# A change to a kernel

A Trainium2 kernel in raw Bass. Each change is traced through the code before it is run; then its result is given, and at the end why.

## The inputs

From the reference program:

~~~python
D_MODEL = 1024
BATCH = 1
SEQ = 1024
DEPTH = 1
DEC_BATCH = 8
DEC_SEQ = 8
PAST_LEN = 2048
PAGE_SIZE = 128
HEAD_DIM = 64
A_WIDTH = D_MODEL // 2
N_HEADS_A = A_WIDTH // HEAD_DIM
IDX_HEADS = 4
IDX_DIM = 64
IDX_SCALE = (IDX_HEADS * IDX_DIM) ** -0.5
ATT_SCALE = HEAD_DIM ** -0.5
TOPK_MAX = 256
Q_BLOCK = 128
REL_BUCKETS = 32
REL_MAX_DIST = 128
HEAD_B = 64
B_WIDTH = D_MODEL // 2
N_HEADS_B = B_WIDTH // HEAD_B
D_DECAY = 64
D_AAA = 64
D_GATE = 128
GN_EPS = 64e-5
D_FF = 4 * D_MODEL
RMS_EPS = 1e-6
RWKV_SPLIT = (B_WIDTH, D_DECAY, B_WIDTH, B_WIDTH, D_AAA, D_GATE)
RWKV_COLS = 3 * B_WIDTH + D_DECAY + D_AAA + D_GATE
RWKV_OFF = 3 * A_WIDTH + IDX_HEADS * IDX_DIM + IDX_DIM + IDX_HEADS
SPLIT_SIZES = (A_WIDTH, A_WIDTH, A_WIDTH, IDX_HEADS * IDX_DIM, IDX_DIM, IDX_HEADS, RWKV_COLS, D_MODEL, D_MODEL)
N_COLS = RWKV_OFF + RWKV_COLS + 2 * D_MODEL
kernel_name = 'hybrid_dsa_rwkv7_gated_step'
~~~

The reference program's inputs, by name, type and shape:

~~~text
x_prompt: float32 [1, 1024, 1024]
x_sample: float32 [8, 8, 1024]
cache_k: float32 [160, 128, 8, 64]
cache_v: float32 [160, 128, 8, 64]
cache_idx_k: float32 [160, 128, 64]
state_wkv: float32 [8, 8, 64, 64]
state_shift: float32 [8, 1024]
page_table: int32 [8, 16]
rel_bias: float32 [32, 8]
norm_mix: float32 [1024]
w_in: float32 [1024, 5700]
rwkv_mu: float32 [1792]
rwkv_w0: float32 [512]
rwkv_w2: float32 [64, 512]
rwkv_a0: float32 [512]
rwkv_a2: float32 [64, 512]
rwkv_g2: float32 [128, 512]
rwkv_k_k: float32 [512]
rwkv_k_a: float32 [512]
rwkv_r_k: float32 [8, 64]
rwkv_ln_w: float32 [512]
rwkv_ln_b: float32 [512]
w_branch_a: float32 [512, 1024]
w_branch_b: float32 [512, 1024]
w_out: float32 [1024, 1024]
norm_mlp: float32 [1024]
w_mlp_in: float32 [1024, 4096]
w_mlp_out: float32 [4096, 1024]
norm_final: float32 [1024]
~~~

## The kernel

This version passes the check below. Parts that the changes do not touch are left out, as marked.

~~~python
import itertools
from contextlib import ExitStack
import concourse.bass as bass
import numpy as np
from concourse import mybir
F32 = mybir.dt.float32
BF16 = mybir.dt.bfloat16
I32 = mybir.dt.int32
ALU = mybir.AluOpType
ACT = mybir.ActivationFunctionType
AX = mybir.AxisListType
ds = bass.ds
D = 1024
KO = D // 128
TP = 1024
NB, ST = 8, 8
TS = NB * ST
NT = TP + TS
NTX = NT + NB
PAST, PAGE = 2048, 128
NPG = PAST // PAGE
HA, DH = 8, 64
HP = HA // 2
# ... lines 24 to 31 left out
B_QI, B_KI, B_R, B_RK, B_RV, B_LO, B_GD, B_Q, B_K, B_V, NBLK = 0, 2, 3, 7, 11, 15, 16, 17, 21, 25, 29
CH = [(0, 384), (384, 384), (768, 320)]
CHX = [(0, 384), (384, 384), (768, 328)]
class Prog:
# ... lines 36 to 43 left out
    def sb(self, name, shape, dt=F32, stack=None):
        return (stack or self.stack).enter_context(self.nc.sbuf_tensor(self._name(name), shape, dt))
    def ps(self, name, shape, stack):
        return stack.enter_context(self.nc.psum_tensor(self._name(name), shape, F32))
    def sem(self, name):
        self.sems.append(self.counts.enter_context(self.nc.semaphore(self._name(name))))
        return self.sems[-1]
# ... lines 51 to 63 left out
        self.eng, self.sem, self.n, self.seen = eng, sem, 0, 0
# ... lines 65 to 78 left out
def constants(nc, p):
    p.ident = p.sb("ident", [128, 128])
    p.ones = p.sb("ones", [128, 128])
# ... lines 82 to 84 left out
    with nc.Block() as block:
        @block.gpsimd
        def _(pool):
            nc.gpsimd.memset(p.ident[:, :], 0.0).then_inc(s, 1)
            nc.gpsimd.memset(p.halves[:, :], 0.0).then_inc(s, 1)
            nc.gpsimd.memset(p.ones[:, :], 1.0).then_inc(s, 1)
# ... lines 91 to 100 left out
def load_x(nc, p, x_prompt, x_sample, state_shift):
    own = ExitStack()
    xn = p.sb("x_rows", [128, 2, D], stack=own)
    ps = p.ps("xT_ps", [128, 2, 2, 512], own)
# ... lines 105 to 110 left out
    with own, nc.Block() as block:
# ... lines 112 to 129 left out
        def _(pe):
            def turn(n, b, rows):
# ... lines 132 to 134 left out
                for k in range(KO):
                    ins = nc.tensor.transpose(ps[:, b, k // 4, (k % 4) * 128:(k % 4) * 128 + rows],
# ... lines 137 to 147 left out
        def evacuate(eng, copy, half):
            def one(n, b, rows):
                eng.wait_ge(turned, n + 1)
                src = ps[:, b, half, :].rearrange("p (k t) -> p k t", k=4)[:, :, 0:rows]
                copy(p.hT[:, half * 4:half * 4 + 4, ds(n * 128, rows)], src).then_inc(moved[half], 1)
# ... lines 153 to 162 left out
def norm_t(nc, p, x, gain, out=None):
    own = ExitStack()
# ... lines 165 to 167 left out
    ps = p.ps("sumsq_ps", [128, 3, 512], own)
# ... lines 169 to 171 left out
    with own, nc.Block() as block:
# ... lines 173 to 180 left out
        def _(act):
# ... lines 182 to 189 left out
            for c, (t0, w) in enumerate(CH):
                act.wait_ge(summed, (c + 1) * KO)
                nc.scalar.activation(rs[:, c, 0:w], ps[:, c, 0:w], ACT.Sqrt, bias=eps[:, 0:1],
                                     scale=1.0 / D).then_inc(rooted, 1)
        @block.tensor
        def _(pe):
            n = 0
            for c, (t0, w) in enumerate(CH):
                for k in range(KO):
                    pe.wait_ge(squared, n + 1)
                    nc.tensor.matmul(ps[:, c, 0:w], p.ones[:, :], sq[:, n % 4, 0:w], start=(k == 0),
# ... lines 201 to 239 left out
def project_score_select(nc, p, w_in, rel_bias, one_hot, idxk_prompt, idxk_sample, cache_idx_k, page_table, shift_prompt,
                         shift_sample, a):
    own = ExitStack()
    def sb(name, shape, dt=F32):
        return p.sb(name, shape, dt, stack=own)
    SLOTS, RING = 4, 4
# ... lines 246 to 250 left out
    pt = sb("page_ids", [1, NB * NPG], I32)
    pages = sb("idx_pages", [128, NB, NPG * 64])
# ... lines 253 to 255 left out
    wd = sb("weighed_dots", [128, 2, NPG * IH * ST])
    sct = sb("scores_T", [128, NPG, TS])
# ... lines 258 to 266 left out
    oh, rb = sb("one_hot", [BUCKETS, NE]), sb("rel_bias_sb", [BUCKETS, HA])
    rbb = sb("rel_bias_wide", [BUCKETS, HA, 128])
    eb = sb("bias_by_distance", [128, HA, NW])
    dif = eb.rearrange("p h m -> p (h m)")[:, 0:NT]
    B = p.ps("first_banks", [128, 8, 512], own)
# ... lines 272 to 276 left out
    S = {n: p.sem("ps_" + n) for n in names}
    w_ready = [p.sem(f"ps_w_in{s}") for s in range(SLOTS)]
    stored = [p.sem(f"ps_stored{s}") for s in range(2)]
    page_in = [[p.sem(f"ps_page_in{b}_{by}") for by in ("sp", "act")] for b in range(NB)]
# ... lines 281 to 292 left out
    BY_ACT = [g for g in range(NPG) if g % 3 == 2]
    BY_SP = [g for g in range(NPG) if g % 3 != 2]
    CHUNK, NEW, ITEM, PASTS, BATCH = 4.9, 46.0, 0.5, 68.0, 1.3
    def load_page(eng, b, g, by):
        page = eng.value_load(pt[0:1, b * NPG + g:b * NPG + g + 1], min_val=0, max_val=cache_idx_k.shape[0] - 1)
        eng.dma_start(pages[:, b, g * 64:g * 64 + 64], cache_idx_k[ds(page, 1), :, :].rearrange("a p d -> (a p) d"))\
            .then_inc(page_in[b][by], 16)
    with own, nc.Block() as block:
        @block.sync
        def _(sp):
            def weights():
                for n, (parts, _, _) in enumerate(blocks):
# ... lines 305 to 307 left out
                    for c0, src in parts:
                        dst = w[:, n % SLOTS, :].rearrange("p (k c) -> p k c", k=KO)[:, :, c0:c0 + src.shape[1]]
                        sp.dma_start(dst, src.rearrange("(k p) c -> p k c", p=128)).then_inc(w_ready[n % SLOTS], 16)
# ... lines 311 to 316 left out
            def once():
                yield -2.0
                sp.dma_start(pt[:, :], page_table.rearrange("b (o g) -> o (b g)", o=1)).then_inc(S["pt_in"], 16)
# ... lines 320 to 340 left out
                sp.wait_ge(S["nb_sub"], 1 + HA)
# ... lines 342 to 344 left out
                for h in range(IH):
                    for e in range(2):
                        src = p.proj[B_QI + h // 2, 64 * (h % 2):64 * (h % 2) + 64, TP:NT]
                        sp.dma_start(qw[64 * e:64 * e + 64, h, :], src).then_inc(S["qw_in"], 16)
                    src = p.proj[B_KI, 64 + h:65 + h, TP:NT].to_broadcast([128, TS])
                    sp.dma_start(qw[:, IH + h, :], src).then_inc(S["qw_in"], 16)
                yield PASTS + 1.0
                mu = a["rwkv_mu"]
                with nc.allow_non_contiguous_dma(reason="one number per channel"):
                    for n, src in enumerate((a["rwkv_w0"], a["rwkv_a0"], a["rwkv_k_k"], a["rwkv_k_a"],
                                             a["rwkv_r_k"].rearrange("h d -> (h d)"), a["rwkv_ln_w"], a["rwkv_ln_b"],
                                             mu[0:512], mu[576:1088], mu[1088:1600])):
                        sp.dma_start(p.vec[:, :, n], src.rearrange("(c p) -> p c", p=128)).then_inc(S["vec_in"], 16)
# ... lines 358 to 387 left out
        def _(pe):
# ... lines 389 to 406 left out
            def bias():
                for n in range(HA):
# ... lines 409 to 459 left out
            def dots_past(b):
# ... lines 461 to 465 left out
                for g in range(NPG):
# ... lines 467 to 471 left out
            def past():
# ... lines 473 to 479 left out
                for q in range(NPG // 4):
# ... lines 481 to 491 left out
        def _(act):
            def keep():
                for n, (_, width, blk) in enumerate(blocks):
                    m_ = n - 5
                    for c, (t0, m) in enumerate(CHX):
# ... lines 497 to 499 left out
                        if n == 0:
                            dst = kw[:, :]
                        elif n < 3:
                            dst = qi[:, n - 1, :]
                        elif n < 5:
                            dst = (low, gd)[n - 3][:, :]
                        else:
                            dst = stage[:, m_ % 2, :]
                            if c == 0 and m_ >= 2:
                                act.wait_ge(stored[m_ % 2], 16 * (m_ // 2))
                        nc.scalar.copy(dst[:, t0:t0 + m], B[0:width, 6 + q % 2, 0:m]).then_inc(S["kept"], 1)
# ... lines 511 to 514 left out
                    act.dma_start(p.proj[blk, 0:width, :], dst).then_inc(sem, 16)
# ... lines 516 to 555 left out
        def _(dve):
# ... lines 557 to 564 left out
            V.tensor_copy(rbb[:, :, :], rb[:, :].rearrange("p (h o) -> p h o", o=1).to_broadcast([BUCKETS, HA, 128]))\
                .then_inc(S["nb_wide"], 1)
            for n in range(HA):
# ... lines 568 to 570 left out
            for g in range(3):
# ... lines 572 to 574 left out
                src = B[0:r, g % 2, 0:a * 128].rearrange("p (a c) -> p a c", a=a)[:, :, 0:68]
                V.tensor_copy(kn[0:r, 4 * g:4 * g + a, :], src).then_inc(S["kw_rows"], 1)
# ... lines 577 to 596 left out
            for b in range(NB):
# ... lines 598 to 604 left out
                wt = qws[:, s, 32:64].rearrange("p (o c) -> p o c", o=1).to_broadcast([128, NPG // 2, 32])
                for e in range(2):
                    V.scalar_tensor_tensor(out=wd[:, s, e * 256:e * 256 + 256].rearrange("p (g c) -> p g c", g=NPG // 2),
                                           in0=B[:, 2 + e, s * 256:s * 256 + 256].rearrange("p (g c) -> p g c", g=NPG // 2),
                                           scalar=0.0, in1=wt, op0=ALU.max, op1=ALU.mult).then_inc(S["weighed"], 1)
                dve.wait_ge(S["weighed"], b * 2 + 2)
                for e in range(2):
                    V.tensor_reduce(sct[:, :, b * ST:b * ST + ST].rearrange("p (g e) t -> p e g t", e=2)[:, e, :, :],
                                    wd[:, s, e * 256:e * 256 + 256].rearrange("p (g h t) -> p g t h", g=NPG // 2, h=IH),
                                    AX.X, ALU.add).then_inc(S["summed"], 1)
            for q in range(NPG // 4):
# ... lines 616 to 672 left out
def rwkv_constants():
# ... lines 674 to 684 left out
    parts = {"tri": np.concatenate([half(strict), half(incl)] * 2, 1),
             "tri_s": np.concatenate([(a * same)[:, :TS] for a in (strict, incl, strict, incl)], 1),
             "lev": np.concatenate([quad(m) for m in lev], 1), "eye32": quad(eye), "eye64": half(eye),
             "lev_s": np.concatenate([m[:, 0:TS] for m in lev[0:3]], 1), "lev0_T": lev[0].T[:, 0:TS].copy()}
    reset = np.ones((128, NT), np.float32)
# ... lines 690 to 698 left out
def rwkv(nc, p, a, wkv_prompt, wkv_sample, const_d):
    own = ExitStack()
    w_in = a["w_in"]
    def sb(name, shape, dt=F32):
        return p.sb(name, shape, dt, stack=own)
# ... lines 704 to 729 left out
    rows = sb("k_b_v_rows", [128, 4, 3, 128])
# ... lines 731 to 749 left out
    B = p.ps("rwkv_banks", [128, 8, 512], own)
    GB, TB, AVB, WXB, EB, SB, YB = 0, 1, 2, 3, 4, 6, 7
# ... lines 752 to 766 left out
    S = {n: p.sem("rw_" + n) for n in (*ROUND, "once_in", "lora_in", "pool", "dve", "h_in", "gate_made",
                                       "gate_kept")}
    gate_w = [p.sem(f"rw_gate_w{b}") for b in range(2)]
    gate_out = [p.sem(f"rw_gate_out{b}") for b in range(2)]
    HS = [slice(64 * h, 64 * h + 64) for h in range(2)]
# ... lines 772 to 779 left out
    with own, nc.Block() as block:
        @block.sync
        def _(sp):
# ... lines 783 to 785 left out
            def load_raw(i):
# ... lines 787 to 791 left out
                for dst, blk, n in ((raw[1], B_RK, "raw_k"), (raw[0], B_R, "raw_r"), (raw[2], B_RV, "raw_v")):
                    sp.dma_start(dst[:, :], p.proj[blk + i]).then_inc(S[n], 16)
            def load_states(i):
                if i:
                    sp.wait_ge(S["out_s"], i * 32)
                for h in range(2):
                    src = a["state_wkv"][:, 2 * i + h, :, :].rearrange("b v k -> v b k")
                    sp.dma_start(sn[:, :, h * 64:h * 64 + 64], src).then_inc(S["state_in"], 16)
# ... lines 800 to 835 left out
        def _(pe):
# ... lines 837 to 875 left out
            def products(i, g):
                if g >= 2:
                    pe.wait_ge(S["a_kept"], i * 8 + 2 * (g - 2) + 2)
                for t in (2 * g, 2 * g + 1):
                    for pair in (CROSS[0:2], CROSS[2:4]):
                        for n, left in enumerate((bt, kt)):
                            for h, e in pair:
                                tok = slice((2 * t + e) * CK, (2 * t + e) * CK + CK)
                                o = (t % 2) * 256 + n * 128
                                ins = MM(B[HS[e], AB[g] + h, o:o + 128].rearrange("p (a c) -> p a c", a=2),
                                         left[HS[h], tok], ar[HS[h], :, tok], start=True, stop=True)
# ... lines 887 to 926 left out
            def turn(i, t):
# ... lines 928 to 930 left out
                for n, src in enumerate((kt[:, tok], bt[:, tok], v[:, tok], ar[:, 0, tok])):
                    ins = nc.tensor.transpose(B[:, TB, n * 128:n * 128 + 128], src, p.ident[:, :])
                ins.then_inc(S["turned"], 1)
            def weigh_values(i, g):
# ... lines 935 to 939 left out
                for j in range(4):
                    t, h = 2 * g + j // 2, j % 2
                    for e in range(2):
                        o = (g % 2) * 256 + j * 64
                        ins = MM(B[HS[e], AVB, o:o + 64], aa[HS[e], 2 * t + h, 2, :], rows[HS[e], t % 4, 2, HS[h]],
                                 start=True, stop=True)
                ins.then_inc(S["av_made"], 1)
            def invert(i, g):
# ... lines 948 to 952 left out
                for j in range(4):
                    for e in range(2):
                        ins = MM(B[HS[e], WXB, j * 128:j * 128 + 128], xw[HS[e], 4 * g + j, :], wa[HS[e], g % 2, j, :],
                                 start=True, stop=True)
                ins.then_inc(S["wx_made"], 1)
            def ends(i, g):
# ... lines 959 to 961 left out
                for t_ in range(2):
                    t = 2 * g + t_
                    for pair in (CROSS[0:2], CROSS[2:4]):
                        def each(kind, left, right, start=True, stop=True):
                            for e, h in pair:
                                o = kind * 128 + t_ * 64
                                ins = MM(B[HS[h], EB + e, o:o + 64], left(e, h), right(e, h), start=start, stop=stop)
                            return ins
                        w_ = lambda e, h: wx[HS[e], g % 2, 2 * t_ + h, 0:64]
                        xa = lambda e, h: wx[HS[e], g % 2, 2 * t_ + h, 64:128]
                        kr, br, vr = (lambda e, h, n=n: rows[HS[e], t % 4, n, HS[h]] for n in range(3))
                        arb = lambda e, h: aa[HS[e], 2 * t + h, 1, :]
                        ark = lambda e, h: aa[HS[e], 2 * t + h, 3, :]
# ... lines 975 to 981 left out
            def carry(i, c_):
# ... lines 983 to 994 left out
                for h in range(2):
                    ins = MM(B[HS[h], SB, (c_ % 2) * 64:(c_ % 2) * 64 + 64], mi[HS[h], c_, :], state(c_)[HS[h], :],
                             start=True, stop=True)
                ins.then_inc(S["s_made"], 1)
                for h in range(2):
                    o = (c_ % 8) * 64
                    ins = MM(B[HS[h], YB, o:o + 64], state(c_)[HS[h], :], rp[HS[h], c_ * CK:c_ * CK + CK],
# ... lines 1002 to 1004 left out
            def sample(i, step):
                if step == 0:
                    pe.wait_ge(S["rows_kept"], i * 2 * NI + 2 * NI)
                    for n, src in enumerate((kt, bt, v)):
                        ins = nc.tensor.transpose(B[0:TS, TB, n * 128:n * 128 + 128], src[:, TP:NT], p.ident[:, :])
                    ins.then_inc(S["s_turned"], 1)
                    pe.wait_ge(S["av_kept"], i * 4 + 4)
                    for h in range(2):
                        for n, left in enumerate((bt, kt)):
                            MM(B[0:TS, 2 + h, n * 128:n * 128 + 128].rearrange("p (a c) -> p a c", a=2),
                               left[HS[h], TP:NT], ar[HS[h], :, TP:NT], start=True, stop=True)
                        ins = MM(B[0:TS, 2 + h, 256:320], ar[HS[h], 0, TP:NT], bt[HS[h], TP:NT], start=True, stop=True)
# ... lines 1017 to 1041 left out
                elif step == 5:
                    pe.wait_ge(S["ss_kept"], i + 1)
                    for h in range(2):
                        MM(B[0:TS, 2 + h, :], ar[HS[h], 0, TP:NT], sst[HS[h], :, :].rearrange("p b v -> p (b v)"), start=True,
                           stop=True)
                    for h in range(2):
                        ins = MM(B[0:TS, 4, 128 + h * 64:192 + h * 64], aas[:, h, 2, :], kbv[:, 2, HS[h]], start=True,
# ... lines 1049 to 1056 left out
                elif step == 7:
                    pe.wait_ge(S["s_uvm"], i + 1)
                    for h in range(2):
                        MM(B[HS[h], TB, :], kbv[:, 0, HS[h]], uvm[:, 1, h, :], start=True, stop=False)
                        ins = MM(B[HS[h], TB, :], kbv[:, 1, HS[h]], uvm[:, 0, h, :], start=False, stop=True)
                    ins.then_inc(S["s_sm"], 1)
                    pe.wait_ge(S["s_uk"], i + 1)
                    for h in range(2):
                        MM(B[HS[h], 5, 0:TS], kbv[:, 2, HS[h]], aas[:, h, 3, :], start=True, stop=False)
                        MM(B[HS[h], 5, 0:TS], us[:, h, :], aas[:, h, 1, :], start=False, stop=True)
                    for b in range(NB):
                        for h in range(2):
                            tok = slice(TP + b * ST, TP + b * ST + ST)
                            ins = MM(B[HS[h], 4, b * ST:b * ST + ST], sst[HS[h], b, :], ar[HS[h], 1, tok], start=True,
# ... lines 1071 to 1150 left out
        def _(act):
# ... lines 1152 to 1210 left out
            def keep_values(i, g):
                act.wait_ge(S["av_made"], i * 4 + g + 1)
                src = B[:, AVB, (g % 2) * 256:(g % 2) * 256 + 256].rearrange("p (j c) -> p j c", j=4)
                nc.scalar.copy(wa[:, g % 2, :, 0:64], src).then_inc(S["av_kept"], 1)
# ... lines 1215 to 1234 left out
            def keep_y(i, g):
                act.wait_ge(S["rp_kept"], i * 4 + g + 1)
                dst = y[:, g * 256:g * 256 + 256].rearrange("p (t e c) -> p e t c", t=2, e=2)
                src = B[:, EB:EB + 2, 384:512].rearrange("p e (t c) -> p e t c", t=2)
                nc.scalar.copy(dst, src).then_inc(S["y0_kept"], 1)
# ... lines 1240 to 1295 left out
        def _(dve):
# ... lines 1297 to 1363 left out
            def keep_x(i, L, l):
# ... lines 1365 to 1372 left out
                elif l < LV - 1:
                    to = xx[:, L, :, :, :].rearrange("p a n c -> p (a n) c")
                    V.tensor_tensor(to, to, B[:, XB[L], :].rearrange("p (n c) -> p n c", n=16), ALU.add)\
# ... lines 1376 to 1413 left out
            def sample(i, step):
# ... lines 1415 to 1438 left out
                elif step == 5:
# ... lines 1440 to 1451 left out
                    for h in range(2):
                        ch.mark(V.tensor_tensor(uvm[:, 1, h, :].rearrange("p (b v) -> p b v", b=NB), b3,
                                                kbv[:, 2, HS[h]].rearrange("p (o v) -> p o v", o=1)
# ... lines 1455 to 1519 left out
SCALE = DH ** -0.5
# ... lines 1521 to 1538 left out
def attention(nc, p, k_prompt, v_prompt, k_sample, v_sample, cache_k, cache_v, page_table):
    own = ExitStack()
    def sb(name, shape, dt=F32):
        return p.sb(name, shape, dt, stack=own)
# ... lines 1543 to 1546 left out
    mx = sb("row_max", [128, 2, 4])
    ng, sm, ri = (sb(n, [128, 2 * NI]) for n in ("minus_max", "row_sum", "row_sum_inverse"))
    pt = sb("probs_T", [128, 8, 512])
    dg = sb("inverse_on_diagonal", [128, 2, 128])
    rb = sb("inverse_of_each_query", [128, 128])
    NQ, QP = 4, NPG // 4
    W = QP * PAGE
    ids = sb("page_ids_kv", [1, NB * NPG], I32)
    kp, vp = sb("k_pages", [128, 2, QP, HA * DH]), sb("v_pages", [128, NPG, HA * DH])
    ktb = sb("k_group_T", [128, 2, HP, W])
    qa, ka, va = (sb(f"{n}_new_T", [128, HP, TS]) for n in "qkv")
    vn = sb("v_new_rows", [128, HA * DH])
    qb = sb("q_block_diag", [128, NB, HP, 32])
    mk = sb("mask_of_batch", [128, NKS], BF16)
    ls = sb("logits_of_batch", [128, 2, NKS])
    mxs, ngs = sb("group_max", [128, 2, NQ + 2]), sb("minus_max_s", [128, 2])
    sms, ris = sb("prob_sum", [128, 2]), sb("prob_sum_inverse", [128, 2])
    pr = sb("probs_by_key", [128, NPG + 1, 128])
    ar = sb("att_of_heads", [128, 128])
    L = p.ps("logits_ps", [128, 2, 512], own)
    T = p.ps("turn_ps", [128, 512], own)
    O = p.ps("att_ps", [128, 512], own)
    KT = p.ps("k_group_T_ps", [128, 2, 512], own)
    X = p.ps("group_logits_ps", [128, 512], own)
    M = p.ps("sample_att_ps", [128, 512], own)
    OS, BK = M[:, 0:128], M[:, 128:256]
    head = 128 * NW
    turns = [("v", g) for g in range(3)] + [("k", g) for g in range(3)]
    for t_ in range(NI):
        turns += [("p", t_, h_, g) for h_ in range(2) for g in range((t_ + 4) // 4)]
    number = {t: n for n, t in enumerate(turns)}
    NTURN, NP, NCH = len(turns), len(turns) - 6, P_BEFORE[NI]
    names = ("bias_in", "near_zero", "in_q", "in_k", "in_v", "scaled", "chunk_made", "chunk_kept", "kept", "mixed",
             "exped", "turned", "turn_kept", "diag", "out_made", "out_kept", "rows_out", "dve",
             "ids", "in", "v_zero", "vn_turned", "vn_made", "q_zero", "q_made", "mk_zero", "pr_zero", "k_turned",
             "kt_act", "kt_dve", "scored", "scored_new", "masked", "masked_new", "max_made", "s_exped", "p_turned",
             "p_act", "p_dve", "v_used", "out", "rows", "back", "done", "mk_in")
    S = {n: p.sem("at_" + n) for n in names}
    k_in = [p.sem(f"at_k_in{j}") for j in range(2)]
    v_in = [p.sem(f"at_v_in{j}") for j in range(NQ)]
    HS = [slice(64 * h, 64 * h + 64) for h in range(2)]
    def tile_key(G, part):
        i, t = divmod(G, NI)
        return 2.11 * i + 0.2 + 1.89 * (P_STEP[t] + (t + 2) * part) / P_STEP[NI]
    def pieces(t):
        n = (t + 1) * 128
        f = n - min(256, n)
        cut = sorted({0, f, n} | {c for c, _ in P_CHUNKS[t]})
        return [(a, b, a >= f) for a, b in zip(cut, cut[1:])]
    with own, nc.Block() as block:
        @block.sync
        def _(sp):
            pages = {}
            def prompt():
                for i in range(HP):
# ... lines 1602 to 1611 left out
                    sp.wait_ge(S["turn_kept"], i * NTURN + 6)
                    for rows, o_p, o_s in ((vr, v_prompt, v_sample), (kr, k_prompt, k_sample)):
                        o_p = o_p.rearrange("b t h d -> (b t) (h d)")[:, i * 128:i * 128 + 128]
                        o_s = o_s.rearrange("b t h d -> (b t) (h d)")[:, i * 128:i * 128 + 128]
                        sp.dma_start(o_p.rearrange("(n p) c -> p n c", p=128), rows[:, 0:NI, :])\
                            .then_inc(S["rows_out"], 16)
                        sp.dma_start(o_s, rows[0:TS, NI, :]).then_inc(S["rows_out"], 16)
            def keys():
                for J in range(NB * NQ):
                    b, j = divmod(J, NQ)
                    yield b + 0.2 * j - 0.18
                    if J >= 2:
                        sp.wait_ge(S["k_turned"], (J - 1) * HP)
                    for g in range(QP):
                        n = b * NPG + j * QP + g
                        pages[n] = sp.value_load(ids[0:1, n:n + 1], min_val=0, max_val=cache_k.shape[0] - 1)
                        sp.dma_start(kp[:, J % 2, g, :],
                                     cache_k[ds(pages[n], 1), :, :, :].rearrange("a p h d -> (a p) (h d)"))\
                            .then_inc(k_in[J % 2], 16)
            def values():
                for b in range(NB):
                    for j in range(NQ):
                        yield b + 0.37 + 0.01 * j if b else 0.65 + 0.01 * j
                        if b:
                            sp.wait_ge(S["v_used"], (b - 1) * NQ + j + 1)
                        for g in range(j * QP, j * QP + QP):
                            page = pages[b * NPG + g] if b * NPG + g in pages else sp.value_load(
                                ids[0:1, b * NPG + g:b * NPG + g + 1], min_val=0, max_val=cache_k.shape[0] - 1)
                            sp.dma_start(vp[:, g, :],
# ... lines 1641 to 1650 left out
            for dst, blk in ((va, B_V), (qa, B_Q), (ka, B_K)):
                sp.dma_start(dst[:, :, :], p.proj[blk:blk + HP, :, TP:NT].rearrange("c p t -> p c t"))\
# ... lines 1653 to 1658 left out
        def _(pool):
# ... lines 1660 to 1663 left out
            nc.gpsimd.memset(pr[:, NPG, :], 0.0).then_inc(S["pr_zero"], 1)
            pool.wait_ge(S["pr_zero"], 1)
            pool.wait_ge(S["bias_in"], 16 * (1 + HA))
# ... lines 1667 to 1671 left out
                nc.gpsimd.tensor_tensor(mb[:, u % 3, 0:w], p.mask[:, M_OFF[t + 1] - w:M_OFF[t + 1]],
                                        p.near[:, 2 * i + h, 256 - w:256], ALU.add).then_inc(S["mixed"], 1)
        @block.tensor
        def _(pe):
            MM = nc.tensor.matmul
            def free_turn(i, key):
                n = i * NTURN + number[key]
                if n:
                    pe.wait_ge(S["turn_kept"], n)
            def logits(G, n):
                i, t = divmod(G, NI)
                if t == 0:
                    pe.wait_ge(S["in_k"], i * 16 + 16)
                    pe.wait_ge(S["scaled"], i + 1)
                c, w = P_CHUNKS[t][n]
                Q = i * NCH + P_BEFORE[t] + n
                if Q:
                    pe.wait_ge(S["chunk_kept"], 2 * Q)
                for h in range(2):
                    MM(L[:, h, 0:w], q[HS[h], t * 128:t * 128 + 128], k[HS[h], c:c + w], start=True, stop=True)\
                        .then_inc(S["chunk_made"], 1)
            def turn_probs(G, h, g):
                i, t = divmod(G, NI)
                pe.wait_ge(S["exped"], 2 * G + h + 1)
                free_turn(i, ("p", t, h, g))
                for j in range(4 * g, min(4 * g + 4, t + 1)):
                    ins = nc.tensor.transpose(T[:, (j % 4) * 128:(j % 4) * 128 + 128],
                                              lg[:, (2 * G + h) % 4, j * 128:j * 128 + 128], p.ident[:, :])
                ins.then_inc(S["turned"], 1)
            def weigh(G, g):
                i, t = divmod(G, NI)
                if g == 0 and G:
                    pe.wait_ge(S["out_kept"], G)
                pe.wait_ge(S["turn_kept"], i * NTURN + number[("p", t, 1, g)] + 1)
                for j in range(4 * g, min(4 * g + 4, t + 1)):
                    for h in range(2):
                        m = (i * NP + number[("p", t, h, g)] - 6) % 8
                        MM(O[HS[h], 0:128], vr[:, j, HS[h]], pt[:, m, (j % 4) * 128:(j % 4) * 128 + 128],
                           start=(j == 0), stop=(j == t))
            def spread_inverse(G):
                pe.wait_ge(S["diag"], 2 * G + 2)
                for h in range(2):
                    ins = MM(O[HS[h], 128:256], p.ones[:, 0:64], dg[:, h, :], start=True, stop=True)
                ins.then_inc(S["out_made"], 1)
            def prompt():
                for i in range(HP):
                    for m, (name, rows) in enumerate((("v", v), ("k", k))):
                        for g in range(3):
                            yield 2.11 * i + 0.03 * (3 * m + g)
                            if g == 0:
                                pe.wait_ge(S["in_" + name], i * 16 + 16)
                            free_turn(i, (name, g))
                            for j in range(4 * g, min(4 * g + 4, NI + 1)):
                                w = 128 if j < NI else TS
                                ins = nc.tensor.transpose(T[0:w, (j % 4) * 128:(j % 4) * 128 + 128],
                                                          rows[:, j * 128:j * 128 + w], p.ident[:, :])
                            ins.then_inc(S["turned"], 1)
                    yield 2.11 * i + 0.18
                    logits(i * NI, 0)
                    for G in range(i * NI, i * NI + NI):
                        t = G % NI
                        more = len(P_CHUNKS[t + 1]) if t + 1 < NI else 0
# ... lines 1734 to 1744 left out
                        for g in range(groups):
                            yield tile_key(G, 0.65 + 0.15 * g)
                            weigh(G, g)
                        spread_inverse(G)
            def turn_keys(b, j, c):
                J = b * NQ + j
                if c == 0:
                    pe.wait_ge(k_in[J % 2], (J // 2 + 1) * 16 * QP)
                n = J * HP + c
                if n >= 2:
                    pe.wait_ge(S["kt_act" if c % 2 else "kt_dve"], n // 2)
                for g in range(QP):
                    ins = nc.tensor.transpose(KT[:, c % 2, g * 128:g * 128 + 128], kp[:, J % 2, g, c * 128:c * 128 + 128],
                                              p.ident[:, :])
                ins.then_inc(S["k_turned"], 1)
            def scores(b, j):
                J = b * NQ + j
                pe.wait_ge(S["kt_act"], (J + 1) * 2)
                pe.wait_ge(S["kt_dve"], (J + 1) * 2)
                if j:
                    pe.wait_ge(S["masked"], J)
                elif b:
                    pe.wait_ge(S["p_dve"], 3 * b)
                for c in range(HP):
                    ins = MM(X[32 * c:32 * c + 32, :], qb[:, b, c, :], ktb[:, J % 2, c, :], start=True, stop=True)
# ... lines 1770 to 1775 left out
            def turn_sample_probs(b, q_):
# ... lines 1777 to 1782 left out
                if q_ < NQ:
                    for g in range(QP):
                        ins = nc.tensor.transpose(X[:, g * 128:g * 128 + 128],
                                                  ls[:, b % 2, (q_ * QP + g) * 128:(q_ * QP + g) * 128 + 128], p.ident[:, :])
# ... lines 1787 to 1789 left out
            def sample_values(b, q_):
# ... lines 1791 to 1794 left out
                if q_ < NQ:
                    pe.wait_ge(v_in[q_], (b + 1) * 16 * QP)
                if q_ == 0 and b:
                    pe.wait_ge(S["done"], 2 * b)
                for g in range(q_ * QP, min(q_ * QP + QP, NPG + 1)):
                    for c in range(HP):
                        right = vp[:, g, c * 128:c * 128 + 128] if g < NPG else vn[:, c * 128:c * 128 + 128]
                        ins = MM(OS[32 * c:32 * c + 32, :], pr[:, g, 32 * c:32 * c + 32], right, start=(g == 0),
                                 stop=(g == NPG))
                ins.then_inc(S["v_used"] if q_ < NQ else S["out"], 1)
            def turn_back(b):
                pe.wait_ge(S["rows"], b + 1)
                nc.tensor.transpose(BK, ar[:, :], p.ident[:, :]).then_inc(S["back"], 1)
            def sample():
                yield -1.0
                pe.wait_ge(S["in"], 48)
                for c in range(HP):
# ... lines 1812 to 1840 left out
        def _(act):
            act.dma_start(p.near[:, :, :], bass.AP(p.bias_d.tensor, 127, [[NW - 1, 128], [head, HA], [1, 256]]))\
                .then_inc(S["bias_in"], 16)
            act.wait_ge(S["near_zero"], 1)
            for n in range(HA):
# ... lines 1846 to 1849 left out
            def keep_turned(i, key):
                n = i * NTURN + number[key]
                act.wait_ge(S["turned"], n + 1)
                if key[0] in "vk":
                    a = min(4, NI + 1 - 4 * key[1])
                    w = 128 if key[1] < 2 else TS
                    rows = vr if key[0] == "v" else kr
                    if i and key[1] == 0:
                        act.wait_ge(S["rows_out"], 64 * i)
                        act.wait_ge(S["out_made"], NI * i)
                    dst, src = rows[0:w, 4 * key[1]:4 * key[1] + a, :], T[0:w, 0:a * 128]
                    src = src.rearrange("p (a c) -> p a c", a=a)
                else:
                    _, t, h, g = key
                    w = min(4, t + 1 - 4 * g) * 128
                    m = i * NP + number[key] - 6
                    if m >= 8:
                        i_, t_ = (m - 8) // NP, turns[(m - 8) % NP + 6][1]
                        act.wait_ge(S["out_made"], i_ * NI + t_ + 1)
                    dst, src = pt[:, m % 8, 0:w], T[:, 0:w]
                nc.scalar.copy(dst, src).then_inc(S["turn_kept"], 1)
            def exp(u):
                t = (u // 2) % NI
                n = (t + 1) * 128
                s = u % (2 * NI)
                act.wait_ge(S["kept"], u + 1)
                nc.scalar.activation(lg[:, u % 4, 0:n], lg[:, u % 4, 0:n], ACT.Exp, bias=ng[:, s:s + 1],
                                     accum_out=sm[:, s:s + 1]).then_inc(S["exped"], 1)
# ... lines 1878 to 1899 left out
            def keep_keys():
                for J in range(NB * NQ):
                    b, j = divmod(J, NQ)
                    for c in (1, 3):
                        yield b + 0.2 * j + 0.05 * c + 0.001
                        act.wait_ge(S["k_turned"], J * HP + c + 1)
                        if J >= 2:
                            act.wait_ge(S["scored"], J - 1)
                        nc.scalar.copy(ktb[:, J % 2, c, :], KT[:, 1, :]).then_inc(S["kt_act"], 1)
            def probs():
# ... lines 1910 to 1913 left out
                for b in range(NB):
# ... lines 1915 to 1918 left out
                    for q_ in (1, 3):
# ... lines 1920 to 1923 left out
                        nc.scalar.copy(pr[:, q_ * QP:q_ * QP + QP, :].rearrange("p g c -> p (g c)"), X[:, :])\
# ... lines 1925 to 1927 left out
        def _(dve):
# ... lines 1929 to 1934 left out
            for h in range(2):
                V.tensor_scalar(qb[HS[h], :, :, h * ST:h * ST + ST],
                                qa[HS[h], :, :].rearrange("p c (b t) -> p b c t", b=NB), SCALE, None, ALU.mult)\
# ... lines 1938 to 1970 left out
            def inverse(u):
# ... lines 1972 to 1974 left out
                V.tensor_scalar(dg[:, u % 2, :], p.ident[:, :], ri[:, s:s + 1], None, ALU.mult).then_inc(S["diag"], 1)
            def out(G):
                i, t = divmod(G, NI)
                dve.wait_ge(S["out_made"], G + 1)
                ch.done(V.tensor_copy(rb[:, :], O[:, 128:256]))
                V.tensor_tensor(p.att_t[:, i, t * 128:t * 128 + 128], O[:, 0:128], rb[:, :], ALU.mult)\
# ... lines 1981 to 2002 left out
            def keep_keys():
                for J in range(NB * NQ):
                    b, j = divmod(J, NQ)
                    for c in (0, 2):
                        yield b + 0.2 * j + 0.05 * c + 0.001
                        dve.wait_ge(S["k_turned"], J * HP + c + 1)
                        if J >= 2:
                            dve.wait_ge(S["scored"], J - 1)
                        V.tensor_copy(ktb[:, J % 2, c, :], KT[:, 0, :]).then_inc(S["kt_dve"], 1)
            def mask(b, j):
                J = b * NQ + j
                s = b % 2
                dve.wait_ge(S["scored"], J + 1)
# ... lines 2016 to 2019 left out
                if j == NQ - 1:
                    if b == 0:
                        dve.wait_ge(S["bias_in"], 16 * (1 + HA))
# ... lines 2023 to 2046 left out
            def attend():
                for b in range(NB):
                    for q_ in (0, 2, 4):
# ... lines 2050 to 2053 left out
                        if q_ < NQ:
                            ins = V.tensor_copy(pr[:, q_ * QP:q_ * QP + QP, :].rearrange("p g c -> p (g c)"), X[:, :])
                        else:
                            ins = V.tensor_copy(pr[0:TS, NPG, :], X[0:TS, 0:128])
# ... lines 2058 to 2065 left out
                    V.tensor_scalar(ar[:, :], OS, ris[:, s:s + 1], None, ALU.mult).then_inc(S["rows"], 1)
                    yield b + 1.46
                    dve.wait_ge(S["back"], b + 1)
                    for h in range(2):
                        src = BK[HS[h], :].rearrange("p (c r) -> p c r", c=HP)[:, :, h * ST:h * ST + ST]
                        V.tensor_copy(p.att_t[HS[h], :, TP + b * ST:TP + b * ST + ST], src).then_inc(S["done"], 1)
# ... lines 2072 to 2074 left out
class Halves:
    SLOTS, SUMS = 3, 2
# ... lines 2077 to 2081 left out
    def __init__(self, nc, p, own, tag, kinds, kts):
# ... lines 2083 to 2085 left out
        self.ps = p.ps(f"ps_{tag}", [128, 2, 3, 512], own)
# ... lines 2087 to 2100 left out
    def load(self, eng, u, src, m1, m2):
# ... lines 2102 to 2104 left out
        k = src.shape[0] // 128
        for n, m in enumerate((m1, m2)):
            eng.dma_start(self.w[:, s, 0:k, 128 * n:128 * n + 128],
                          src[:, m:m + 128].rearrange("(k p) c -> p k c", p=128)).then_inc(self.w_in[s], 16)
# ... lines 2109 to 2120 left out
    def multiply(self, pe, u, right, before=None):
# ... lines 2122 to 2127 left out
        for step in self.STEPS:
            if step == "P5":
                pe.wait_ge(self.summed, u + 1)
            for c in range(2):
# ... lines 2132 to 2134 left out
                for k in range(kt):
                    if before and c == 0:
                        before(step, k)
                    ins = self.nc.tensor.matmul(self.ps[:, c, self.BANK[step], 0:272], left[step][:, k, :],
                                                right[step][:, k, 272 * c:272 * c + 272],
                                                start=(k == 0 and step in self.OPENS), stop=(k == kt - 1),
                                                skip_group_check=True)
                ins.then_inc(self.made, 1)
    def out(self, eng, u, step, c):
        eng.wait_ge(self.made, self.nth_made(u, step, c))
        return self.ps[:, c, self.BANK[step], 0:272]
# ... lines 2146 to 2152 left out
    def keep_by_act(self, act, u, rows, steps=BY_ACT):
# ... lines 2154 to 2156 left out
    def add_by_dve(self, dve, u, step, rows):
        for c in range(2):
            ps = self.out(dve, u, step, c)
            if step in self.BEFORE:
                dve.wait_ge(*self.nth_kept(u, self.BEFORE[step], c))
            to = self.target(step, rows, c)
            self.nc.vector.tensor_tensor(to, to, ps, ALU.add).then_inc(self.by_dve, 1)
# ... lines 2164 to 2167 left out
def merge_and_mlp(nc, p, x1, w_a, w_b, w_out, gain, w_1, w_2):
    own = ExitStack()
# ... lines 2170 to 2182 left out
    sq = p.ps("squares_ps", [128, 2, 512], own)
# ... lines 2184 to 2195 left out
    with own, nc.Block() as block:
# ... lines 2197 to 2230 left out
        def _(pe):
# ... lines 2232 to 2239 left out
            def norm_sums():
                pe.wait_ge(sq_added, 4 * KO)
                for c in range(4):
                    if c >= 2:
                        pe.wait_ge(rooted, c - 1)
                    nc.tensor.matmul(sq[:, c % 2, 0:272], p.ones[:, :], rs[:, 272 * c:272 * c + 272], start=True,
# ... lines 2246 to 2414 left out
def norm_rows_out(nc, p, x, gain, y_prompt, y_sample):
    own = ExitStack()
    rows = p.sb("y_rows", [128, 4, D], stack=own)
# ... lines 2418 to 2421 left out
    ps = p.ps("y_ps", [128, 4, D], own)
# ... lines 2423 to 2429 left out
    with own, nc.Block() as block:
# ... lines 2431 to 2434 left out
        def _(pe):
            for n in range(N):
                if n >= 4:
                    pe.wait_ge(kept, n - 3)
                for k in range(KO):
                    ins = nc.tensor.transpose(ps[0:W[n], n % 4, k * 128:k * 128 + 128],
# ... lines 2441 to 2443 left out
        def _(act):
            def square(n):
                act.wait_ge(turned, n + 1)
                nc.scalar.activation(sq[0:W[n], n % 2, :], ps[0:W[n], n % 4, :], ACT.Square,
# ... lines 2448 to 2457 left out
        def _(dve):
            ch = Chain(dve, chain)
            dve.wait_ge(gain_in, 16)
            for n in range(N):
# ... lines 2462 to 2465 left out
                nc.vector.scalar_tensor_tensor(out=rows[0:W[n], n % 4, :], in0=ps[0:W[n], n % 4, :],
# ... lines 2467 to 2469 left out
        def _(sp):
            sp.dma_start(gain_rows[:, :], bass.AP(gain.tensor, 0, [[0, 128], [1, D]])).then_inc(gain_in, 16)
            for n in range(N):
                sp.wait_ge(kept, n + 1)
                dst = yp[n * 128:n * 128 + 128, :] if n < NI else ys
                sp.dma_start(dst, rows[0:W[n], n % 4, :]).then_inc(out[n % 4], 16)
            for s in range(4):
                sp.wait_ge(out[s], 16 * len(range(s, N, 4)))
def hybrid_step(nc, a, o, const_d, one_hot):
# ... lines 2479 to 2483 left out
    p.bias_d = p.dram("bias_by_distance_d", (HA, 128, NW))
# ... lines 2485 to 2487 left out
    with stack:
# ... lines 2489 to 2505 left out
        with ExitStack() as seen:
            p.near = p.sb("near", [128, HA, 256], stack=seen)
# ... lines 2508 to 2518 left out
_OUTS = {"y_prompt": (1, TP, D), "y_sample": (NB, ST, D), "k_prompt": (1, TP, HA, DH), "v_prompt": (1, TP, HA, DH),
         "idxk_prompt": (1, TP, 64), "wkv_prompt": (1, 8, 64, 64), "shift_prompt": (1, D),
         "k_sample": (NB, ST, HA, DH), "v_sample": (NB, ST, HA, DH), "idxk_sample": (NB, ST, 64),
# ... lines 2522 to 2541 left out
~~~

## The check

Each version is built for the chip and then run in the instruction-level simulator with its race detector on. The run must end, and the outputs must be finite and agree with the reference within bounds. A version can fail by a data race, a semaphore race, a deadlock, NaN or inf, wrong values, a read of memory that it has not written, or a refusal by the build. The simulator fills memory that was never written with NaN and refuses most reads of bytes that still belong to an earlier tile.

## Change 1, to the kernel above

~~~diff
--- before.py
+++ after.py
@@ -1564,12 +1564,11 @@
     pr = sb("probs_by_key", [128, NPG + 1, 128])
     ar = sb("att_of_heads", [128, 128])
     L = p.ps("logits_ps", [128, 2, 512], own)
-    T = p.ps("turn_ps", [128, 512], own)
-    O = p.ps("att_ps", [128, 512], own)
+    T = p.ps("turn_ps", [128, 2, 512], own)
+    OM = p.ps("att_ps", [128, 512], own)
     KT = p.ps("k_group_T_ps", [128, 2, 512], own)
     X = p.ps("group_logits_ps", [128, 512], own)
-    M = p.ps("sample_att_ps", [128, 512], own)
-    OS, BK = M[:, 0:128], M[:, 128:256]
+    O, OS, BK = OM[:, 0:256], OM[:, 256:384], OM[:, 384:512]
     head = 128 * NW
     turns = [("v", g) for g in range(3)] + [("k", g) for g in range(3)]
     for t_ in range(NI):
@@ -1676,8 +1675,9 @@
             MM = nc.tensor.matmul
             def free_turn(i, key):
                 n = i * NTURN + number[key]
-                if n:
-                    pe.wait_ge(S["turn_kept"], n)
+                if n >= 2:
+                    pe.wait_ge(S["turn_kept"], n - 1)
+                return T[:, n % 2, :]
             def logits(G, n):
                 i, t = divmod(G, NI)
                 if t == 0:
@@ -1693,9 +1693,9 @@
             def turn_probs(G, h, g):
                 i, t = divmod(G, NI)
                 pe.wait_ge(S["exped"], 2 * G + h + 1)
-                free_turn(i, ("p", t, h, g))
+                to = free_turn(i, ("p", t, h, g))
                 for j in range(4 * g, min(4 * g + 4, t + 1)):
-                    ins = nc.tensor.transpose(T[:, (j % 4) * 128:(j % 4) * 128 + 128],
+                    ins = nc.tensor.transpose(to[:, (j % 4) * 128:(j % 4) * 128 + 128],
                                               lg[:, (2 * G + h) % 4, j * 128:j * 128 + 128], p.ident[:, :])
                 ins.then_inc(S["turned"], 1)
             def weigh(G, g):
@@ -1707,11 +1707,12 @@
                     for h in range(2):
                         m = (i * NP + number[("p", t, h, g)] - 6) % 8
                         MM(O[HS[h], 0:128], vr[:, j, HS[h]], pt[:, m, (j % 4) * 128:(j % 4) * 128 + 128],
-                           start=(j == 0), stop=(j == t))
+                           start=(j == 0), stop=(j == t), skip_group_check=True)
             def spread_inverse(G):
                 pe.wait_ge(S["diag"], 2 * G + 2)
                 for h in range(2):
-                    ins = MM(O[HS[h], 128:256], p.ones[:, 0:64], dg[:, h, :], start=True, stop=True)
+                    ins = MM(O[HS[h], 128:256], p.ones[:, 0:64], dg[:, h, :], start=True, stop=True,
+                             skip_group_check=True)
                 ins.then_inc(S["out_made"], 1)
             def prompt():
                 for i in range(HP):
@@ -1720,10 +1721,10 @@
                             yield 2.11 * i + 0.03 * (3 * m + g)
                             if g == 0:
                                 pe.wait_ge(S["in_" + name], i * 16 + 16)
-                            free_turn(i, (name, g))
+                            to = free_turn(i, (name, g))
                             for j in range(4 * g, min(4 * g + 4, NI + 1)):
                                 w = 128 if j < NI else TS
-                                ins = nc.tensor.transpose(T[0:w, (j % 4) * 128:(j % 4) * 128 + 128],
+                                ins = nc.tensor.transpose(to[0:w, (j % 4) * 128:(j % 4) * 128 + 128],
                                                           rows[:, j * 128:j * 128 + w], p.ident[:, :])
                             ins.then_inc(S["turned"], 1)
                     yield 2.11 * i + 0.18
@@ -1800,7 +1801,7 @@
                     for c in range(HP):
                         right = vp[:, g, c * 128:c * 128 + 128] if g < NPG else vn[:, c * 128:c * 128 + 128]
                         ins = MM(OS[32 * c:32 * c + 32, :], pr[:, g, 32 * c:32 * c + 32], right, start=(g == 0),
-                                 stop=(g == NPG))
+                                 stop=(g == NPG), skip_group_check=True)
                 ins.then_inc(S["v_used"] if q_ < NQ else S["out"], 1)
             def turn_back(b):
                 pe.wait_ge(S["rows"], b + 1)
@@ -1857,7 +1858,7 @@
                     if i and key[1] == 0:
                         act.wait_ge(S["rows_out"], 64 * i)
                         act.wait_ge(S["out_made"], NI * i)
-                    dst, src = rows[0:w, 4 * key[1]:4 * key[1] + a, :], T[0:w, 0:a * 128]
+                    dst, src = rows[0:w, 4 * key[1]:4 * key[1] + a, :], T[0:w, n % 2, 0:a * 128]
                     src = src.rearrange("p (a c) -> p a c", a=a)
                 else:
                     _, t, h, g = key
@@ -1866,7 +1867,7 @@
                     if m >= 8:
                         i_, t_ = (m - 8) // NP, turns[(m - 8) % NP + 6][1]
                         act.wait_ge(S["out_made"], i_ * NI + t_ + 1)
-                    dst, src = pt[:, m % 8, 0:w], T[:, 0:w]
+                    dst, src = pt[:, m % 8, 0:w], T[:, n % 2, 0:w]
                 nc.scalar.copy(dst, src).then_inc(S["turn_kept"], 1)
             def exp(u):
                 t = (u // 2) % NI
~~~

### Trace

1. Hunks, in order.
- PSUM declarations: `T` grows from one bank to two. `O` (was its own bank), `OS` and `BK` (were bank `M`) become columns 0:256, 256:384 and 384:512 of one bank, `OM`.
- `free_turn`: the wait becomes `turn_kept >= n - 1` for `n >= 2`, and it returns `T[:, n % 2, :]`.
- `turn_probs`, and the v/k turns in `prompt`: write through `to`.
- `weigh`, `spread_inverse`, `sample_values`: gain `skip_group_check=True`. The `start` and `stop` flags are unchanged.
- `keep_turned`: both sources become `T[.., n % 2, ..]`.

2. Space. Before: L 2, T 1, O 1, KT 2, X 1, M 1, which is 8 banks. After: L 2, T 2, OM 1, KT 2, X 1, which is 8 banks. `OM` is 512 fp32, exactly one bank. It fits.

3. Can the second `T` slot be overwritten too early?
- `n` is global: `i * NTURN + number[key]`. PE increments `turned` once per turn and ACT increments `turn_kept` once per turn, in the same order.
- n=0 and n=1 use slots 0 and 1 with no wait, and neither has an earlier user.
- n=2 reuses slot 0 and waits for `turn_kept >= 1`, which means turn 0 is copied. n=3 waits for 2, so turn 1 is copied.
- Middle trip, n = NTURN (i=1, `("v", 0)`): it waits for NTURN-1 copies, so turn NTURN-2 is out, and that turn has the same parity. The last n follows the same rule.
- ACT waits `turned >= n + 1` and reads slot `n % 2` with the same n, which is assigned on the first line of `keep_turned`, above both branches.
The ring closes on `pe.wait_ge(S["turn_kept"], n - 1)`.

4. Does the looser wait expose other buffers?
- `pt` slots are written by ACT, still behind `out_made` when `m >= 8`.
- `weigh` still waits `turn_kept >= i * NTURN + number[("p", t, 1, g)] + 1`, so its `pt` operand is copied.
- `vr` and `kr` still wait on `rows_out` and `out_made`.
- The wait is weaker than before and its increments are unchanged, so it adds no cycle.
Shapes: `to` is [128, 512], so `to[0:w, ...]` is legal. ACT's source `T[0:w, n % 2, 0:a * 128]` is two-dimensional before the rearrange. Nothing is found in the `T` change.

5. `O`, `OS`, `BK` now share a bank. Do their byte ranges overlap?
- `weigh` writes columns 0:128 of O, and `spread_inverse` writes 128:256.
- `sample_values` writes `OS[32 * c:32 * c + 32, :]`, bank columns 256:384. `turn_back` writes 384:512.
The byte ranges are disjoint. Addresses alone do not settle the accumulation state, however.

6. Which accumulation groups stay open across other PE work?
- `sample_values(b, q_)` is called per quarter. With NPG=16 and QP=4: q_=0 covers g=0..3, q_=1 covers 4..7, q_=2 covers 8..11, q_=3 covers 12..15, and q_=4 covers g=16. Start is `g == 0` and stop is `g == NPG`, so one group in OS stays open over five calls.
- Between calls there are waits: `pe.wait_ge(v_in[q_], ...)` here.
- `weigh(G, g)` opens O at j=0. For t >= 4 it spans two calls with `yield tile_key(G, 0.65 + 0.15 * g)` between them.

7. What does a `start=True` matmul clear? The Trainium skill's PSUM page says that the first-matmul flag clears the written bits over the whole 2 KiB bank on every 32-partition quadrant the output touches, whichever columns it writes. It also says that two open groups in one bank and quadrant cannot both use that flag: the first group's next matmul overwrites its partial sum, with no error.
- `weigh` at j=0 writes `O[HS[0], 0:128]` and `O[HS[1], 0:128]`: partitions 0-63 and 64-127, all four quadrants.
- `spread_inverse` uses `start=True` on both halves too, again four quadrants.
- `sample_values` at g=0 uses `start=True` on c=0..3, one quadrant each, four in all.
So any prompt tile issued between two quarters of an OS group clears OS's bits. The next `sample_values` matmul then overwrites columns 256:384 and the earlier pages are lost. In the other direction, g=0 of a sample group clears an O group open between its two calls. `skip_group_check=True` does not change the flags.

8. Are prompt and sample really interleaved on PE?
- Both are generators yielding sort keys. Prompt keys run from `2.11 * i` with `tile_key` = 2.11*i + 0.2 + up to 1.89, so from 0 to about 8.4 over four head pairs and 32 tiles.
- The sample side is spaced one unit per batch: the keys are turned at `b + 0.2 * j`, and DVE's copy back is at `b + 1.46`. Eight batches cover the same range.
- The SP queue yields values at `b + 0.37` and waits on `v_used` per quarter of the previous batch, which fits a group spread over a stretch of keys.
- The merging loop and the yields around `sample_values` are in left-out lines, so the exact quarter a tile falls into cannot be printed.
- A unit of key holds about 32/8.4, close to 4 tiles. Each tile brings two clearing events: the `weigh` start and `spread_inverse`. With eight OS groups, each of five calls, missing all of them would need each batch's five calls to be contiguous, which the per-quarter structure argues against.

9. A trip by hand, on a likely placing. Batch b, q_=0: g=0 starts and pages 1..3 add, giving OS = sum of pages 0..3. A prompt tile then issues `weigh` with j=0, and the bits of all quadrants are cleared for columns 0:512. At q_=1, g=4 has `start=False`, finds clear bits and overwrites: OS = page 4. Pages 5..7 add. The final OS misses pages 0..3, while `ris` still holds the inverse of the full probability sum. `ar` is finite and wrong, and reaches `p.att_t[..., TP + b * ST:...]` through `BK`, then `y_sample`.

10. Does `turn_back` harm too? A transpose into BK clears the same bits. Its own OS group is already finished, because `turn_back` waits for `rows`; but an O group with t >= 4 that is open at that point is hit.

11. Bank conflict. DVE's `out(G)` reads `O[:, 128:256]` and `O[:, 0:128]`. `sample_values(b, q_)` writes OS waiting on `v_in` and `done`, and none of its own printed waits names `out_kept`. `V.tensor_scalar(ar[:, :], OS, ...)` is likewise unordered with `weigh`. By the Trainium skill a PE write and a DVE read of one bank and quadrant collide, even at different columns. On the chip this is a hazard. Whether the detector reports it for disjoint columns is not shown: passing code also lays two slots in one bank (`B[:, 2 + e, s * 256:...]`, `AVB` with `(g % 2) * 256`), though the PE waits there are left out. It depends on the schedule.

12. NaN or unwritten reads: every overwritten element holds a finite partial product, and DVE reads only columns that were written.

13. Weighing. The `T` ring is sound, and the bank count is met. Met on practically any interleaving of the two generators is the loss of written bits in the shared `OM` bank, which leaves finite but wrong attention. The bank collision is possible and ranks second. The forecast is wrong values.

Verdict before the run: it gives wrong values (chance of passing: 5 in 100).

### Result

The version failed with a data race.

~~~text
PsumBankConflict: PSUM bank conflict (core 0): DVE READ(att_ps) and the earlier PE WRITE(att_ps) both use PSUM bank 4, partitions 0-31, and nothing orders them: the earlier instruction is PE instruction #7453 and engine DVE is only synchronized with PE instructions through #7440.
Prior Instruction I-16260 :  PE Matmult out=[dt.float32@att_ps_set+256:[[512, 32], [1, 128]]] in=[dt.float32@v_pages_set+1536:[[8192, 128], [1, 128]], dt.float32@probs_by_key_set+384:[[2176, 128], [1, 32]]] start_tensor_calc=False stop_tensor_calc=False tile_size=(128, 32) tile_position=(0, 0) 
Current Instruction I-19808 : DVE TensorCopy wait:S[at_out_made]>=6 out=[dt.float32@inverse_of_each_query_set:[[128, 128], [1, 128]]] in=[dt.float32@att_ps_set+128:[[512, 128], [1, 128]]]  update:S[at_dve]++1
~~~

## Trying a fix

Step 11 found this conflict: I-16260 is `sample_values` writing `OS`, columns 256:384 of `att_ps`; I-19808 is `out` reading `O[:, 128:256]` after `at_out_made` 6, synchronized through PE #7440, not #7453. Step 7's bit clearing needs separate `O` and `M` banks too; `KT` can supply one.

~~~diff
--- before.py
+++ after.py
@@ -1566,8 +1566,9 @@
     L = p.ps("logits_ps", [128, 2, 512], own)
     T = p.ps("turn_ps", [128, 2, 512], own)
-    OM = p.ps("att_ps", [128, 512], own)
-    KT = p.ps("k_group_T_ps", [128, 2, 512], own)
+    O = p.ps("att_ps", [128, 512], own)
+    KT = p.ps("k_group_T_ps", [128, 1, 512], own)
     X = p.ps("group_logits_ps", [128, 512], own)
-    O, OS, BK = OM[:, 0:256], OM[:, 256:384], OM[:, 384:512]
+    M = p.ps("sample_att_ps", [128, 512], own)
+    OS, BK = M[:, 0:128], M[:, 128:256]
     head = 128 * NW
     turns = [("v", g) for g in range(3)] + [("k", g) for g in range(3)]
@@ -1753,8 +1754,8 @@
                     pe.wait_ge(k_in[J % 2], (J // 2 + 1) * 16 * QP)
                 n = J * HP + c
-                if n >= 2:
-                    pe.wait_ge(S["kt_act" if c % 2 else "kt_dve"], n // 2)
+                if n:
+                    pe.wait_ge(S["kt_dve" if c % 2 else "kt_act"], (n + 1) // 2)
                 for g in range(QP):
-                    ins = nc.tensor.transpose(KT[:, c % 2, g * 128:g * 128 + 128], kp[:, J % 2, g, c * 128:c * 128 + 128],
+                    ins = nc.tensor.transpose(KT[:, 0, g * 128:g * 128 + 128], kp[:, J % 2, g, c * 128:c * 128 + 128],
                                               p.ident[:, :])
                 ins.then_inc(S["k_turned"], 1)
@@ -1907,5 +1908,5 @@
                         if J >= 2:
                             act.wait_ge(S["scored"], J - 1)
-                        nc.scalar.copy(ktb[:, J % 2, c, :], KT[:, 1, :]).then_inc(S["kt_act"], 1)
+                        nc.scalar.copy(ktb[:, J % 2, c, :], KT[:, 0, :]).then_inc(S["kt_act"], 1)
             def probs():
                 yield -1.0
~~~

`O` and `M` regain separate banks and `T` keeps two; L 2, T 2, O 1, KT 1, X 1, M 1 make 8. Each key turn now waits for the preceding copy, alternately by DVE and ACT. The copy keys lie 0.05 apart, so a cycle is unlikely. The main risk is a left-out use of `KT[:, 1, :]`, or left-out turn keys that make the tighter wait deadlock. Chance of passing: 77 in 100.

The patched version passed the check.

The run confirms that separate `O` and `M` banks end the conflict; it was not run on a chip. The patch cures the fault and keeps both `T` banks. It gives up the second `KT` bank: every key turn after the first now waits for the copy of the turn before it, an overlap lost. No run tested the `KT` hunks alone, and the loss of written bits was never shown by a run.

## Why change 1 failed

Accesses to PSUM by two different engines must be ordered by bank and 32-partition quadrant, not by column. The Trainium skill's PSUM page reports, for a TensorE write against a VectorE read there, an error and wrong data, disjoint columns included, so a chip would be harmed when the two overlap. Before the change `sample_values` and `out` had the same printed waits; the separate banks of `O` and `M` protected them.

The trace in hindsight. Step 11 reached the real pair, DVE's read of `O` against the `OS` writes, but left open whether the detector reports disjoint columns, and step 13 ranked it second. After `spread_inverse` raises `out_made`, PE may go straight into `sample_values` while DVE still has to read, and the message names such a pair. The reported failure is this race, not the forecast wrong values; no comparison of outputs is shown.

The lost written bits of steps 7 to 9 are a sound second fault by the PSUM page, but no run showed it. The patched version does not have it: prompt and sample groups no longer share a bank.

Step 10 says that a transpose into `BK` clears the bits. The page states that of every transpose of 1- or 2-byte elements; for these fp32 tiles it rests on the transpose carrying the first-matmul flag, which no printed line shows.

To carry over. When a change packs PSUM regions of independent streams into one bank, check the accesses of TensorE, VectorE and ScalarE to one region against those of the other two engines to the rest of the bank, reads and writes alike, by bank and quadrant and not by column. Here an unordered TensorE write and VectorE read failed the check, with no comparison of values.
